# Two transformer blocks over 512 tokens with split-operand matrix products

A Trainium2 kernel in raw Bass, and a series of changes to it. Each change is traced through the code, then its result is given.

The kernel fills one instruction list per engine through `Queues.put`, and `emit` later writes the lists out with semaphore waits. Every named entry adds 1 to its engine's semaphore, or 16 to the semaphore named for a DMA, and `after` names the entries whose numbers it waits for; a wait that the engine has already made is not repeated. Operands are split into a high and a low float32r part, so that `mm3` forms each product from three matmuls into a PSUM bank. Banks and scratch slots are handed on with `take` and `free`, where `free` records the entries that the next user must wait for. Generators run by `staggered` and `in_step` interleave the scalar and vector halves of neighbouring blocks.

## The inputs

The reference program's inputs, by name, type and shape:

~~~text
x: float32 [1, 512, 1024]
mix_norm: float32 [1, 1024]
w_in: float32 [1, 1024, 4352]
b_in: float32 [1, 4352]
sinks: float32 [1, 8]
conv_w: float32 [1, 3, 512]
w_attn_branch: float32 [1, 512, 1024]
w_conv_branch: float32 [1, 512, 1024]
w_out: float32 [1, 1024, 1024]
ffn_norm: float32 [1, 1024]
w_up: float32 [1, 1024, 5632]
ffn_conv_w: float32 [1, 3, 5632]
w_down: float32 [1, 2816, 1024]
final_norm: float32 [1024]
positions_2: int32 [512]
norm_gain_2: float32 [2, 1024]
w_in_2: float32 [2, 1024, 4096]
w_out_2: float32 [2, 1024, 1024]
rel_bias_2: float32 [2, 8, 513]
final_gain_2: float32 [1024]
~~~

## The kernel

This version passes the check below. Parts that the changes do not touch are left out, as marked.

~~~python
from contextlib import ExitStack
import numpy as np
import concourse.bass as bass
from concourse import mybir
ACT = mybir.ActivationFunctionType
ALU = mybir.AluOpType
F32 = mybir.dt.float32
F32R = mybir.dt.float32r
I32 = mybir.dt.int32
AX = mybir.AxisListType
MASKED = -1e30
ROUND = float(1.5 * 2 ** 23)
WH, WL, Z = 0, 3072, 6144
XH, XL = Z, Z + 4096
QA, QB, K1A, K1B, K2, VV = Z + 8192, Z + 10240, Z + 12288, Z + 12800, Z + 13312, Z + 13824
P1H, P1L = Z + 14848, Z + 15872
MH, ML = Z + 8192, Z + 12288
AH, AL, CH, CL = Z + 16896, Z + 18944, Z + 20992, Z + 23040
GH, GL = Z + 8192, Z + 16384
AV, RVH, RVL = Z + 8192, Z + 12288, Z + 14336
YRH, YRL = AV, AV + 2048
QK = Z + 16384
P2H, P2L = Z + 21504, Z + 23168
YAH, YAL = Z + 24832, Z + 26880
R_COLS = Z + 28928
RAW, H = 0, 3072
ID = 7168
PV = 7296
PV_BIN, PV_CW, PV_FC, PV_G1, PV_G2, PV_GF, PV_GN, PV_SINK, PV_INV = 0, 34, 46, 178, 186, 194, 202, 218, 226
PV_COLS = 227
SMALL = PV + PV_COLS
COS, SIN = 7680, 8192
RB, ACC, T0 = 8704, 9216, 9728
Y = 11264
F_COLS = Y + 6760
XIN, JUNK = Y, Y + 4096
MASK, S1, P1, VF, CC, U1, CV = (Y, Y + 256, Y + 1280, Y + 3328, Y + 3840, Y + 4352, Y + 4864)
TA, TC = S1, S1 + 1024
CG, CVV, TH, TR = Y, Y + 1024, Y + 2048, Y + 2560
SB, PB, DT, HK, SG, OB, RO = (Y, Y + 1280, Y + 2560, Y + 3584, Y + 4608, Y + 5632, Y + 6144)
PARTS = [list(range(0, 8)), list(range(8, 16)), list(range(16, 22))]
RET_SLOTS = ((17, 18), (19, 20), (21, 22), (23, 24))
SLOTS = ["q1", "k1", "g0", "g1", "q2", "k2", "v4", "v5", "g2", "q3", "k3", "g3", "q4", "k4", "v6",
         "v7", "q5", "k5", "g4", "q6", "k6", "q7", "k7", "g5", "g6", "g7"]
def tall(w, c0, nk=8, k0=0):
    return [(w, [(128 * (k0 + k), 128)], c0, 128) for k in range(nk)]
def wide(w, ks, cols):
    return [(w, [(128 * k, 128)], c, 128) for k in ks for c in cols]
def qcols(ks, ts):
    out = []
    for k in ks:
        for t in ts:
            out.append(("w_in", [(128 * k, 128)], 64 * t, 64))
            out.append(("w_in", [(128 * k, 128)], 64 * (4 + t), 64))
    return out
def attn_rows(c0):
    return [("w_attn_branch", [(64 * t, 64), (64 * (4 + t), 64)], c0, 128) for t in range(4)]
def item_col(i, what):
    if i < 4:
        return {"q": 0, "k": 512, "g": 1536}[what] + 128 * i
    return {"q": 2048, "k": 2560, "g": 3584}[what] + 128 * (i - 4)
# ... lines 62 to 112 left out
class Queues:
    def __init__(self):
        self.q = {e: [] for e in ("sync", "scalar", "vector", "gpsimd", "tensor")}
        self.count = {}
        self.at = {}
    def put(self, engine, name, after, fn, sem=None, step=1):
        if name is not None:
            sem = sem or engine
            self.count[sem] = self.count.get(sem, 0) + step
            assert name not in self.at, name
            self.at[name] = (sem, self.count[sem])
        for w in after:
            assert w in self.at, (name, w)
        self.q[engine].append((name, [self.at[w] for w in after], fn, sem, step))
    def A(self, name, after, fn):
        self.put("scalar", name, after, fn)
    def V(self, name, after, fn):
        self.put("vector", name, after, fn)
    def G(self, name, after, fn):
        self.put("gpsimd", name, after, fn)
    def T(self, name, after, fn):
        self.put("tensor", name, after, fn)
    def dma(self, name, after, out, src, sem, engine="sync"):
        self.put(engine, name, after, lambda e: e.dma_start(out, src), sem=sem, step=16)
    def emit(self, engine, e, sems):
        waited = {}
        for name, waits, fn, sem, step in self.q[engine]:
            for s, v in waits:
                if waited.get(s, 0) < v:
                    e.wait_ge(sems[s], v)
                    waited[s] = v
            inst = fn(e)
            if name is not None:
                inst.then_inc(sems[sem], step)
def two_blocks_kernel(nc, w_units, consts, dmat, x, pvec, positions, rel, gain, out, stop=None):
# ... lines 148 to 151 left out
    NU = len(keys)
    ctx = ExitStack()
    with ctx:
        RA = ctx.enter_context(nc.sbuf_tensor("RA", [128, R_COLS], F32R))
        FA = ctx.enter_context(nc.sbuf_tensor("FA", [128, F_COLS], F32))
        PS = [ctx.enter_context(nc.psum_tensor(f"ps{i}", [128, 512], F32)) for i in range(8)]
        Q = Queues()
        A, V, G, T, dma = Q.A, Q.V, Q.G, Q.T, Q.dma
        def R(c, n=512, p0=0, p1=128):
            return RA[p0:p1, c:c + n]
        def Rf(c, n=512, p0=0, p1=128):
            return RA[p0:p1, c:c + n].bitcast(F32)
        def F(c, n=512, p0=0, p1=128):
            return FA[p0:p1, c:c + n]
        def steps(ap, dims):
            return bass.AP(ap.tensor, ap.offset, [list(ap.ap[0])] + dims)
        def bank(b, n=512, c=0, p0=0, p1=128):
            return PS[b][p0:p1, c:c + n]
        small_next = [SMALL]
        def columns(n):
            c = small_next[0]
            small_next[0] += n
            assert small_next[0] <= COS
            return c
        def copy(dst, src):
            return lambda eng: eng.activation(dst, src, ACT.Copy)
        def func(dst, src, f, scale=1.0, bias=0.0, accum=None):
            if accum is None:
                return lambda eng: eng.activation(dst, src, f, bias=bias, scale=scale)
            return lambda eng: eng.activation(dst, src, f, bias=bias, scale=scale, accum_out=accum)
        def tt(dst, a, b, op):
            return lambda eng: eng.tensor_tensor(dst, a, b, op)
        def sub(dst, a, b):
            return tt(dst, a, b, ALU.subtract)
        def mul(dst, a, b):
            return tt(dst, a, b, ALU.mult)
        def add(dst, a, b):
            return tt(dst, a, b, ALU.add)
        def stt(dst, a, s, b, op0, op1):
            return lambda eng: eng.scalar_tensor_tensor(dst, a, s, b, op0=op0, op1=op1)
        def ts(dst, src, s1, op0, s2=None, op1=None):
            if s2 is None:
                return lambda e: e.tensor_scalar(dst, src, s1, None, op0=op0)
            return lambda e: e.tensor_scalar(dst, src, s1, s2, op0=op0, op1=op1)
        def recip(dst, src):
            return lambda e: e.reciprocal(dst, src)
        def mmul(dst, a, b, start, stop_):
            return lambda e: e.matmul(dst, a, b, start=start, stop=stop_)
        freed, held = {}, set()
        def take(x):
            assert x not in held, x
            held.add(x)
            return freed.pop(x, [])
        def free(x, *names):
            held.discard(x)
            freed[x] = list(names)
        def in_step(chains):
            chains = [c for c in chains if c is not None]
            while chains:
                chains = [c for c in chains if next(c, 0) is None]
        def staggered(chains):
            chains = list(chains)
            for n in range(len(chains) + 1):
                if n < len(chains):
                    next(chains[n], 0)
                if n:
                    in_step([chains[n - 1]])
        later = []
        def catch_up(n):
            in_step([later.pop(0)() for _ in range(min(n, len(later)))])
        midway = []
        def at_half():
            jobs = midway[:]
            del midway[:]
            for job in jobs:
                job()
# ... lines 228 to 234 left out
        def load_to(u):
            while issued[0] <= min(u, NU - 1):
                v = issued[0]
                n = widths[v]
                dma(f"raw.{v}", [f"wl.{v - 3}"] if v >= 3 else [], F(RAW + 1024 * (v % 3), n),
                    w_units[v][:, 0:n], f"raw{v % 3}")
                issued[0] += 1
        def prepare_to(u):
            while prepared[0] <= min(u, NU - 1):
# ... lines 244 to 252 left out
                if v == f3 + 4:
                    wait.append("1s.10.1")
                A(f"wh.{v}", wait, copy(R(h, n), F(RAW + 1024 * (v % 3), n)))
                V(f"wl.{v}", [f"wh.{v}"], sub(R(l, n), F(RAW + 1024 * (v % 3), n), Rf(h, n)))
                prepared[0] += 1
                load_to(v + 3)
        def unit(key):
            u = index[key]
            prepare_to(u + 2)
            return u
        def mm3(o, sh, sl, mh, ml, start, stop_, after=(), name=None):
            T(None, after, mmul(o, sh, mh, start, False))
            T(None, [], mmul(o, sh, ml, False, False))
            T(name, [], mmul(o, sl, mh, False, stop_))
        def gemm_tall(key, b, xh, xl, nk=8, xafter=None):
            u = unit(key)
            h, l = w_slot[u]
            for k in range(nk):
                after = [f"wl.{u}"] + take(f"bank{b}") if k == 0 else []
                if xafter is not None:
                    after = after + xafter(k)
                mm3(bank(b), R(h + 128 * k, 128), R(l + 128 * k, 128), R(xh(k)), R(xl(k)),
                    k == 0, k == nk - 1, after, f"gemm.{key}" if k == nk - 1 else None)
                if k == nk // 2 - 1:
                    at_half()
        def gemm_pair(keys_, banks, xh, xl, nk=8, xafter=None):
            us = [unit(keys_[0]), index[keys_[1]]]
            for k in range(nk):
# ... lines 281 to 287 left out
                at_half()
        def gemm_wide(key, ks, banks, xh, xl, first, last, xafter):
            u = unit(key)
            h, l = w_slot[u]
# ... lines 292 to 329 left out
        def next_bank(banks):
            b = banks[ring[0] % len(banks)]
            ring[0] += 1
            return b
        tr = [0]
        def t_slot():
            s = tr[0] % 3
            tr[0] += 1
            return T0 + 512 * s, f"t{s}"
        def turn_squares(tag, src, b, after):
            for t in range(4):
                T(f"{tag}.sT" if t == 3 else None, after + ["ident"] + take(f"bank{b}") if t == 0 else [],
                  lambda e, t=t: e.transpose(bank(b, 128, 128 * t), F(src + 128 * t, 128), F(ID, 128)))
        def sum_squares(tag, b, dst):
            V(f"{tag}.ss", [f"{tag}.sT"], lambda e: e.tensor_reduce(
                F(dst, 4), bank(b).rearrange("p (t f) -> p t f", t=4), AX.X, ALU.add))
            free(f"bank{b}", f"{tag}.ss")
        def col_rstd(tag, ms, dst, tmp, after, n=4):
            A(f"{tag}.s", after, func(F(tmp, n), F(ms, n), ACT.Sqrt))
            V(f"{tag}.r", [f"{tag}.s"], recip(F(dst, n), F(tmp, n)))
            V(f"{tag}.t", [f"{tag}.r"], mul(F(tmp, n), F(ms, n), F(dst, n)))
            V(f"{tag}.u", [f"{tag}.t"], stt(F(tmp, n), F(tmp, n), -0.5, F(dst, n), ALU.mult, ALU.mult))
            V(tag, [f"{tag}.u"], stt(F(dst, n), F(tmp, n), 1.5, F(dst, n), ALU.add, ALU.mult))
        def bit_rstd(tag, ss, ms, dst, tmp, after, scale, eps, E=G):
            if ss is not None:
                E(f"{tag}.m", after, ts(F(ms, 4), F(ss, 4), scale, ALU.mult, eps, ALU.add))
                after = [f"{tag}.m"]
            y, t = F(dst, 4), F(tmp, 4)
            E(f"{tag}.b", after, lambda e: e.tensor_copy(t, F(ms, 4).bitcast(I32)))
            E(f"{tag}.c", [f"{tag}.b"], ts(t, t, -0.5, ALU.mult, float(0x5F3759DF), ALU.add))
            E(f"{tag}.d", [f"{tag}.c"], lambda e: e.tensor_copy(y.bitcast(I32), t))
            prev = f"{tag}.d"
            for n in range(3):
                last = tag if n == 2 else f"{tag}.y{n}"
                E(f"{tag}.t{n}", [prev], mul(t, F(ms, 4), y))
                if E is V:
                    V(f"{tag}.u{n}", [f"{tag}.t{n}"], stt(t, t, -0.5, y, ALU.mult, ALU.mult))
                    V(last, [f"{tag}.u{n}"], stt(y, t, 1.5, y, ALU.add, ALU.mult))
                else:
                    G(f"{tag}.u{n}", [f"{tag}.t{n}"], mul(t, t, y))
                    G(f"{tag}.v{n}", [f"{tag}.u{n}"], ts(t, t, -0.5, ALU.mult, 1.5, ALU.add))
                    G(last, [f"{tag}.v{n}"], mul(y, t, y))
                prev = last
        def spread(tag, col, b, after):
            for t in range(4):
                T(tag if t == 3 else None, after + ["ident"] + take(f"bank{b}") if t == 0 else [],
                  lambda e, t=t: e.transpose(bank(b, 128, 128 * t), F(col + t, 1).to_broadcast([128, 128]),
                                             F(ID, 128)))
        def finish():
            with nc.Block() as block:
                sems = {s: ctx.enter_context(nc.semaphore(f"s_{s}")) for s in Q.count}
                @block.sync
                def _(e):
                    Q.emit("sync", e, sems)
                    for s in sorted(Q.count):
                        if s.startswith("out") or stop:
                            e.wait_ge(sems[s], Q.count[s])
                @block.scalar
                def _(e):
                    Q.emit("scalar", e, sems)
                @block.vector
                def _(e):
                    Q.emit("vector", e, sems)
                @block.gpsimd
                def _(e):
                    Q.emit("gpsimd", e, sems)
                @block.tensor
                def _(e):
                    Q.emit("tensor", e, sems)
        dma("ident", [], F(ID, 128), consts[0], "c0")
        x_cols = x[0].rearrange("(t p) c -> p t c", t=4)
        def load_x(j):
            dma(f"x.{j}", [], steps(F(XIN + 256 * j, 256), [[1024, 4], [1, 256]]),
                x_cols[:, :, 256 * j:256 * j + 256], f"x{j}")
        load_x(0)
        dma("pvec", [], F(PV, PV_COLS), pvec, "c1")
        load_to(0)
        load_x(1)
        load_to(1)
        load_x(2)
        load_x(3)
        load_to(2)
        HB, NSINK, SS, MS, RC, TMP = columns(16), columns(8), columns(4), columns(4), columns(4), columns(4)
        SQ = columns(8)
        V("one", [], lambda e: e.memset(F(TMP, 4), 1.0))
        A("table", ["one"], func(F(RC, 4), F(TMP, 4), ACT.Exp))
        xh = lambda k: XH + 512 * k
        xl = lambda k: XL + 512 * k
        xt_bank = lambda k: (0, 5, 6, 7)[k % 4]
        def turn_x(k):
            for t in range(4):
                b = xt_bank(k)
                T(f"xT.{k}" if t == 3 else None, [f"x.{k // 2}", "ident"] + take(f"bank{b}") if t == 0 else [],
                  lambda e, t=t, b=b: e.transpose(bank(b, 128, 128 * t), F(XIN + 1024 * t + 128 * k, 128), F(ID, 128)))
        def first_operand(k):
            b, gain = xt_bank(k), F(PV + PV_G1 + k, 1)
            A(f"xh.{k}", [f"xT.{k}", "pvec"], func(R(xh(k)), bank(b), ACT.Copy, scale=gain))
            yield
            V(f"xl.{k}", [f"xh.{k}"], stt(R(xl(k)), bank(b), gain, Rf(xh(k)), ALU.mult, ALU.subtract))
        def keep_x(k):
            b = xt_bank(k)
            (V if k < 4 else A)(f"h0.{k}", [f"xl.{k}"], (lambda e: e.tensor_copy(F(H + 512 * k), bank(b))) if k < 4 else copy(F(H + 512 * k), bank(b)))
            free(f"bank{b}", f"h0.{k}")
        def square_x(half):
            for t in range(4):
                A(f"ss.{half}.{t}", [f"x.{2 * half}", f"x.{2 * half + 1}"] + [f"ss.0.{t}"] * half, func(
                    F(JUNK + 512 * t, 512), F(XIN + 1024 * t + 512 * half, 512), ACT.Square, accum=F(SQ + 4 * half + t, 1)))
        for k in range(4):
            turn_x(k)
        staggered(first_operand(k) for k in range(2))
        prepare_to(0)
        staggered(first_operand(k) for k in range(2, 4))
        for k in range(4):
            keep_x(k)
        square_x(0)
        V("nsink", ["pvec"], ts(F(NSINK, 8), F(PV + PV_SINK, 8), -1.0, ALU.mult))
        V("hb", ["pvec"], ts(F(HB, 16), F(PV + PV_BIN + 18, 16), 0.5, ALU.mult))
        def stacked_q(key, b, qa, qb, after, bias=None, scale=1.0, src=None):
            of = (lambda p: bank(b, 512, 0, p, p + 64)) if src is None else (lambda p: F(src[0], 512, p, p + 64))
            for n, (q, p) in enumerate(((qa, 0), (qb, 64))):
                f = ACT.Copy if bias is None else ACT.Identity
                bb = 0.0 if bias is None else F(bias, 1, p, p + 64)
                A(f"{key}.h{n}", after, func(R(q, 512, p, p + 64), of(p), f, scale=scale, bias=bb))
            yield
            for n, (q, p) in enumerate(((qa, 0), (qb, 64))):
                dst, hi = R(q, 512, 64 - p, 128 - p), Rf(q, 512, p, p + 64)
                if bias is None:
                    fn = stt(dst, of(p), scale, hi, ALU.mult, ALU.subtract)
                else:
                    fn = stt(dst, of(p), F(bias, 1, p, p + 64), hi, ALU.add, ALU.subtract)
                V(f"{key}.l{n}", [f"{key}.h1"], fn)
            free(f"bank{b}" if src is None else src[1], f"{key}.l1")
        def stacked_k(key, b, k1a, k1b, k2, after, bias=None):
            n = 0
            for k1, p in ((k1a, 0), (k1b, 64)):
                for d in (p, 64 - p):
                    src = bank(b, 512, 0, p, p + 64)
                    f = ACT.Copy if bias is None else ACT.Identity
                    bb = 0.0 if bias is None else F(bias, 1, p, p + 64)
                    A(f"{key}.h{n}", after, func(R(k1, 512, d, d + 64), src, f, bias=bb))
                    n += 1
            yield
            for n, (k1, p) in enumerate(((k1a, 0), (k1b, 64))):
                src = bank(b, 512, 0, p, p + 64)
                dst, hi = R(k2, 512, p, p + 64), Rf(k1, 512, p, p + 64)
                if bias is None:
                    fn = sub(dst, src, hi)
                else:
                    fn = stt(dst, src, F(bias, 1, p, p + 64), hi, ALU.add, ALU.subtract)
                V(f"{key}.l{n}", [f"{key}.h3"], fn)
            free(f"bank{b}", f"{key}.l1")
        def stacked_scores(o, q, k1, k2, head, i, k0, nk, after, name):
            p = 64 * head
            T(None, after, mmul(o, R(q + 128 * i, 128), R(k1 + k0, nk), True, False))
            T(name, [], mmul(o, R(q + 128 * i, 128, p, p + 64), R(k2 + k0, nk, p, p + 64), False, True))
        def stacked_v(key, b, dst, after):
            src = bank(b).rearrange("p (h d) -> p h d", h=8)
            d = lambda c: steps(R(dst + c, 64), [[128, 8], [1, 64]])
            return src, d(0), d(64)
        def normalise(tag, k, gain_col, ready, read, engine=V):
            t, tn = t_slot()
            V(f"{tag}.f{k}", [ready] + take(tn), stt(F(t), F(H + 512 * k), F(gain_col + k, 1), F(RB), ALU.mult, ALU.mult))
            A(f"{tag}.h{k}", [f"{tag}.f{k}", read], copy(R(xh(k)), F(t)))
            yield
            engine(f"{tag}.l{k}", [f"{tag}.h{k}"], sub(R(xl(k)), F(t), Rf(xh(k))))
            free(tn, f"{tag}.l{k}")
        NORMALISED = ([], [0, 1], [2, 3], [4, 5, 6, 7])
        qb = [1, 2, 3, 4]
        bin_ = PV + PV_BIN
        for g in range(4):
            gemm_wide(f"q.w{g}", [2 * g, 2 * g + 1], qb, xh, xl, g == 0, g == 3, lambda k: [f"xl.{k}"])
            if g == 0:
                for k in range(4, 8):
                    turn_x(k)
                square_x(1)
                V("ss", ["ss.0.3", "ss.1.3"], add(F(SS, 4), F(SQ, 4), F(SQ + 4, 4)))
                bit_rstd("rc", SS, MS, RC, TMP, ["ss"], 1.0 / 1024, 1e-5, V)
                staggered(first_operand(k) for k in range(4, 8))
                keep_x(4)
                def spread_rstd():
                    spread("rb", RC, 0, ["rc"])
                    A("rn", ["rb"], copy(F(RB), bank(0)))
                    free("bank0", "rn")
                midway.append(spread_rstd)
            if g == 1:
                for k in range(5, 8):
                    keep_x(k)
            staggered(normalise("x0", k, PV + PV_G1, "rn", f"gemm.q.w{k // 2}", (V, G)[k % 2]) for k in NORMALISED[g])
        dma("mask", ["ss.1.3", "xT.7"], F(MASK, 256), consts[1:3].rearrange("a p q -> p a q"), "c2")
        gemm_tall("k", 5, xh, xl, 8, lambda k: [f"x0.l{k}"])
        def q_evacuate(m):
            t, tn = t_slot()
            V(f"qn.{m}", ["gemm.q.w3"] + take(tn), mul(F(t), bank(qb[m]), F(RB)))
            free(f"bank{qb[m]}", f"qn.{m}")
            yield from stacked_q(f"q{m}", qb[m], QA + 512 * m, QB + 512 * m, [f"qn.{m}"], bin_ + m, src=(t, tn))
        k_split = stacked_k("k", 5, K1A, K1B, K2, ["gemm.k"], bin_ + 4)
        staggered([q_evacuate(0), q_evacuate(1), k_split, q_evacuate(2), q_evacuate(3)])
        gemm_tall("v", 6, xh, xl)
        A("vf", ["gemm.v"], func(F(VF), bank(6), ACT.Identity, bias=F(bin_ + 5, 1)))
        free("bank6", "vf")
        stages = [(n, g) for n in range(4) for g in range(2)]
        DEN, ND, RD, SE = columns(8), columns(8), columns(8), columns(8)
        small = lambda base, s, n=4: F(base + 4 * (s % 2), n)
        def a_scores(s):
            n, g = stages[s]
            k0 = 128 * max(n - 1, 0)
            nk = 128 * (n + 1) - k0
            for t in range(4):
                b = 4 + t // 2
                after = take(f"bank{b}") if t % 2 == 0 else []
                if s == 0:
                    after = after + ["k.l1", "q3.l1"]
                stacked_scores(bank(b, nk, 256 * (t % 2)), (QA, QB)[g] + 512 * t, (K1A, K1B)[g], K2, g, n,
                               k0, nk, after, f"S.{s}.{t}")
        def a_softmax(s):
            n, g = stages[s]
            nk = 256 if n else 128
            mc = MASK if n else MASK + 128
            pb = P1 + 1024 * (s % 2)
            for t in range(4):
                b = 4 + t // 2
                head = 4 * g + t
                after = [f"S.{s}.{2 * (t // 2) + 1}", "mask"] + take(f"s1.{t}")
# ... lines 553 to 557 left out
                A(f"e.{s}.{t}", [f"m.{s}.{t}"] + take(f"p1.{s % 2}.{t}"), func(
                    F(pb + 256 * t, nk), F(S1 + 256 * t, nk), ACT.Exp, scale=-1.0,
                    bias=small(ND + t, s, 1), accum=small(DEN + t, s, 1)))
                free(f"s1.{t}", f"e.{s}.{t}")
            V(f"sm.{s}", [f"m.{s}.3"], add(small(SE, s), F(PV + PV_SINK + 4 * g, 4), small(ND, s)))
            A(f"se.{s}", [f"sm.{s}"], func(small(SE, s), small(SE, s), ACT.Exp))
            yield
# ... lines 565 to 580 left out
        def a_split(s):
            n, g = stages[s]
            blocks = range(2 if n else 1)
            for j in blocks:
                A(f"pTh.{s}.{j}", [f"pT.{s}.{j}"] + take(f"pt1.{j}"), copy(R(P1H + 512 * j), bank(6 + j)))
            yield
            for j in blocks:
                V(f"pTl.{s}.{j}", [f"pTh.{s}.{j}"], sub(R(P1L + 512 * j), bank(6 + j), Rf(P1H + 512 * j)))
                free(f"bank{6 + j}", f"pTl.{s}.{j}")
        def a_values(s):
# ... lines 591 to 602 left out
        def both_halves(tag, after, head, dst):
            p, o = 64 * head, 64 - 64 * head
            A(f"{tag}.o", after, func(F(dst, 512, p, p + 64), bank(3, 512, 0, o, o + 64), ACT.Copy))
            yield
            V(tag, [f"{tag}.o"], add(F(dst, 512, p, p + 64), F(dst, 512, p, p + 64), bank(3, 512, 0, p, p + 64)))
            free("bank3", tag)
        def a_finish(s):
# ... lines 610 to 614 left out
            src = F(t, 512, p0, p1).rearrange("p (t q) -> p t q", t=4)
            A(f"ah.{s}", [f"as.{s}"], copy(d(AH), src))
            yield
            V(f"al.{s}", [f"ah.{s}"], sub(d(AL), src, d(AH).bitcast(F32)))
            free(tn, f"al.{s}")
        def a_slot(s, evacuate):
# ... lines 621 to 699 left out
        for m in range(8):
            for w, tab, col in (("ga", TA, 0), ("gc", TC, 8)):
                key = f"{w}{m}"
                b = next_bank(B8)
                gemm_tall(key, b, xh, xl)
                A(f"{w}t.{m}", [f"gemm.{key}"] + take(f"{w}{m % 2}"), func(
                    F(tab + 512 * (m % 2)), bank(b), ACT.Tanh, scale=0.5, bias=F(HB + col + m, 1)))
# ... lines 707 to 722 left out
            else:
                in_step([merge(m, ba, bc)])
        if stop == "merged":
            return finish()
        def squares(tag, m, after, acc, engine=V):
            if m == 0:
                A(f"{tag}q.0", after + take(tag), func(F(acc), F(H), ACT.Square))
                return
            t, tn = t_slot()
            A(f"{tag}q.{m}", after + take(tn), func(F(t), F(H + 512 * m), ACT.Square))
            engine(f"{tag}a.{m}", [f"{tag}q.{m}", f"{tag}q.0"] + ([f"{tag}a.{m - 1}"] if m > 1 else []),
                   add(F(acc), F(acc), F(t)))
            free(tn, f"{tag}a.{m}")
        def residual(done, b, m, gain_col, tag, xread):
            V(f"{tag}h.{m}", [done], stt(F(H + 512 * m), bank(b), 0.5, F(H + 512 * m), ALU.mult, ALU.add))
            free(f"bank{b}", f"{tag}h.{m}")
            squares(tag, m, [f"{tag}h.{m}"], ACC, G)
            gain = F(PV + gain_col + m, 1)
            A(f"{tag}g.{m}", [f"{tag}h.{m}", xread], func(R(xh(m)), F(H + 512 * m), ACT.Copy, scale=gain))
            yield
            V(f"{tag}l.{m}", [f"{tag}g.{m}"], stt(R(xl(m)), F(H + 512 * m), gain, Rf(xh(m)), ALU.mult, ALU.subtract))
        mh = lambda k: MH + 512 * k
        ml = lambda k: ML + 512 * k
        def project(tag, banks, xh, xl, nk, xafter, job):
            gemm_pair([f"{tag}0", f"{tag}1"], banks[:2], xh, xl, nk, xafter)
            later.append(lambda: job(0, banks[0]))
            later.append(lambda: job(1, banks[1]))
            for m in range(2, 8):
                gemm_tall(f"{tag}{m}", banks[m], xh, xl, nk)
                later.append(lambda m=m: job(m, banks[m]))
                catch_up(2)
        project("o", [next_bank(B8) for _ in range(8)], mh, ml, 8, lambda k: [f"ml.{k}"],
                lambda m, b: residual(f"gemm.o{m}", b, m, PV_G2, "n2", "gemm.gc7"))
        if stop == "wout":
            return finish()
        act_of = lambda j: j if j < 16 else j - 16
        def ffn_half(j, w, b, done, first=False):
            cb = (CG, CVV)[w] + 512 * (j % 2)
            nm = "gv"[w]
            tap = lambda i: F(PV + PV_FC + 3 * (j + 22 * w) + i, 1)
            u = lambda n: bank(b, n)
            tn = None
            if first:
                t, tn = t_slot()
                u = lambda n: F(t, n)
                V(f"u{nm}.{j}", [done, "rn2"] + take(tn), mul(F(t), bank(b), F(RB)))
                free(f"bank{b}", f"u{nm}.{j}")
                done = f"u{nm}.{j}"
# ... lines 771 to 775 left out
        def ffn_act(j):
# ... lines 777 to 782 left out
            V(f"ac.{j}", [f"sg.{j}", f"t0v.{j}"], mul(F(cg), F(cg), F(cv)))
            free(f"cv{j % 2}", f"ac.{j}")
            A(f"ach.{j}", [f"ac.{j}"] + (["gemm.d0.7"] if j == 16 else []), copy(R(GH + c), F(cg)))
            yield
            V(f"acl.{j}", [f"ach.{j}"], sub(R(GL + c), F(cg), Rf(GH + c)))
            free(f"cg{j % 2}", f"acl.{j}")
        def half_job(j, w, b, done, first=False):
            yield from ffn_half(j, w, b, done, first)
            if w:
                yield from ffn_act(j)
        ub = [next_bank(B8) for _ in range(4)]
        sb_, rb_ = next_bank(B8), next_bank(B8)
        raw_x = lambda k: [f"n2l.{k}"]
        for g in range(4):
            gemm_wide(f"u.w{g}", [2 * g, 2 * g + 1], ub, xh, xl, g == 0, g == 3, raw_x)
            if g == 0:
                turn_squares("n2", ACC, sb_, ["n2a.7"])
                free("n2", "n2.sT")
                sum_squares("n2", sb_, SS)
                bit_rstd("n2.rc", SS, MS, RC, TMP, ["n2.ss"], 1.0 / 1024, 1e-5, V)
            if g == 1:
                spread("n2.rb", RC, rb_, ["n2.rc"])
                A("rn2", ["n2.rb"], copy(F(RB), bank(rb_)))
                free(f"bank{rb_}", "rn2")
            staggered(normalise("x2", k, PV + PV_G2, "rn2", f"gemm.u.w{k // 2}") for k in NORMALISED[g])
        for j in range(2):
            for w in range(2):
                later.append(lambda j=j, w=w: half_job(j, w, ub[2 * j + w], "gemm.u.w3", True))
        def up_pair(j):
            for w, nm in ((0, "ug"), (1, "uv")):
                b = next_bank(B8)
                gemm_tall(f"{nm}{j}", b, xh, xl, 8, (lambda k: [f"x2.l{k}"]) if j == 2 else None)
                later.append(lambda b=b, w=w, nm=nm: half_job(j, w, b, f"gemm.{nm}{j}"))
                catch_up(2 if w == 0 and j % 2 == 0 and len(later) > 1 else 1)
        posw, t_a, t_b, t_c, t_d, t_e = (TR + 512 * i for i in range(6))
        dma("pos", ["mc.7"], F(posw).bitcast(I32), positions.rearrange("(o n) -> o n", o=1).to_broadcast([128, 512]), "c3")
        G("tr.p", ["pos"], lambda e: e.tensor_copy(F(t_a), F(posw).bitcast(I32)))
        gi = [0]
        def g_step(fn):
            prev = f"tr.{gi[0]}" if gi[0] else "tr.p"
            gi[0] += 1
            G(f"tr.{gi[0]}", [prev], fn)
        ang, hi_, lo_, acc, prod, whole = F(t_a), F(t_b), F(t_c), F(t_d), F(t_e), F(posw)
        g_step(ts(ang, ang, F(PV + PV_INV, 1), ALU.mult))
        g_step(ts(prod, ang, 4097.0, ALU.mult))
        g_step(sub(whole, prod, ang))
        g_step(sub(hi_, prod, whole))
        g_step(sub(lo_, ang, hi_))
        g_step(lambda e: e.memset(acc, 0.0))
        inv2pi = 0x28BE60DB9391054A
        pieces = [float((inv2pi >> (50 - 12 * j)) & 0xFFF) * 2.0 ** (-12 * j - 14) for j in range(5)]
        for j in (4, 3, 2, 1, 0):
            for w in (lo_, hi_):
                g_step(ts(prod, w, pieces[j], ALU.mult))
                for _ in range(2):
                    g_step(ts(whole, prod, ROUND, ALU.add, ROUND, ALU.subtract))
                    g_step(sub(prod, prod, whole))
                g_step(add(acc, acc, prod))
        g_step(ts(whole, acc, ROUND, ALU.add, ROUND, ALU.subtract))
        g_step(sub(acc, acc, whole))
        g_step(ts(prod, acc, 0.25, ALU.add))
        g_step(ts(whole, prod, ROUND, ALU.add, ROUND, ALU.subtract))
        g_step(sub(prod, prod, whole))
        trig_ready = f"tr.{gi[0]}"
        TWO_PI = 6.2831845
        def trig():
            A("cos", [trig_ready], func(F(COS), prod, ACT.Sin, scale=TWO_PI))
            A("sin.a", [trig_ready], func(F(SIN, 512, 0, 64), F(t_d, 512, 0, 64), ACT.Sin, scale=TWO_PI))
            A("sin", ["sin.a"], func(F(SIN, 512, 64, 128), F(t_d, 512, 64, 128), ACT.Sin, scale=-TWO_PI))
        gh = lambda j: GH + 512 * act_of(j)
        gl = lambda j: GL + 512 * act_of(j)
        def down(part, m, b):
            V(f"d{part}h.{m}", [f"gemm.d{part}.{m}"], stt(F(H + 512 * m), bank(b), 0.5, F(H + 512 * m), ALU.mult, ALU.add))
            free(f"bank{b}", f"d{part}h.{m}")
# ... lines 857 to 874 left out
        GG, GF2 = columns(8), columns(8)
        V("gg", ["pvec"], mul(F(GG, 8), F(PV + PV_GF, 8), F(PV + PV_GN, 8)))
        V("gf2", ["pvec"], mul(F(GF2, 8), F(PV + PV_GF, 8), F(PV + PV_GF, 8)))
        def final_1(m, b):
            V(f"fh.{m}", [f"gemm.d2.{m}"], stt(F(H + 512 * m), bank(b), 0.5, F(H + 512 * m), ALU.mult, ALU.add))
            free(f"bank{b}", f"fh.{m}")
            t, tn = (ACC, "f1") if m == 0 else t_slot()
            A(f"f1q.{m}", [f"fh.{m}"] + take(tn), func(F(t), F(H + 512 * m), ACT.Square))
            gain = F(GG + m, 1)
            A(f"fg.{m}", [f"fh.{m}", "gg", "gemm.uv21"], func(R(xh(m)), F(H + 512 * m), ACT.Copy, scale=gain))
            yield
            if m == 0:
                V("f2a.0", ["f1q.0", "gf2", "sin"], ts(F(SG), F(ACC), F(GF2, 1), ALU.mult))
            else:
                G(f"f1a.{m}", [f"f1q.{m}", "f2a.0"] + ([f"f1a.{m - 1}"] if m > 1 else []), add(F(ACC), F(ACC), F(t)))
                V(f"f2a.{m}", [f"f1q.{m}", f"f2a.{m - 1}"], stt(F(SG), F(t), F(GF2 + m, 1), F(SG), ALU.mult, ALU.add))
                free(tn, f"f1a.{m}", f"f2a.{m}")
            V(f"fl.{m}", [f"fg.{m}"], stt(R(xl(m)), F(H + 512 * m), gain, Rf(xh(m)), ALU.mult, ALU.subtract))
        free("f1", "n2.sT")
        project("d2.", [next_bank(B8) for _ in range(8)], lambda k: gh(16 + k), lambda k: gl(16 + k), 6,
# ... lines 895 to 904 left out
        for l in range(2):
            pre = str(l)
            gcol = GG if l == 0 else PV + PV_GN + 8
            xready = (lambda k: [f"fl.{k}"]) if l == 0 else (lambda k: [f"n3l.{k}"])
            rcol = R12 if l == 0 else RC
            for g in range(4):
                token_major(f"{l}v{g}", [2 * g, 2 * g + 1], [(t, 0) for t in range(4)], 512,
                            g == 0, g == 3, xready)
                if g == 0 and l == 0:
                    turn_squares("f1", ACC, 4, ["f1a.7"])
                    free("f1", "f1.sT")
                    turn_squares("f2", SG, 5, ["f2a.7"])
                    sum_squares("f1", 4, SS)
                    sum_squares("f2", 5, SS2)
                    V("f1.ms", ["f1.ss"], ts(F(MS, 4), F(SS, 4), 1.0 / 1024, ALU.mult, 1e-5, ALU.add))
                    V("f2.a", ["f2.ss"], ts(F(MS2, 4), F(SS2, 4), 1.0 / 1024, ALU.mult))
                    V("f2.b", ["f1.ms"], ts(F(RC2, 4), F(MS, 4), eps, ALU.mult))
                    V("f2.ms", ["f2.a", "f2.b"], add(F(MS2, 4), F(MS2, 4), F(RC2, 4)))
                    bit_rstd("0rcol", None, MS2, R12, TMP, ["f2.ms"], None, None, V)
                    bit_rstd("f1.rc", None, MS, RC, TMP2, ["f1.ms"], None, None)
                if g == 0 and l == 1:
                    turn_squares("n3", ACC, 4, ["n3a.7"])
                    free("n3", "n3.sT")
                    free("acc", "n3.sT")
                    sum_squares("n3", 4, SS)
                    bit_rstd("1rcol", SS, MS, RC, TMP, ["n3.ss"], 1.0 / 1024, eps, V)
                if g == 1:
                    spread(f"{pre}rb", rcol, 4, [f"{pre}rcol"])
                    A(f"{pre}rn", [f"{pre}rb"], copy(F(RB), bank(4)))
                    free("bank4", f"{pre}rn")
                if g == 2 and l == 0:
                    spread("r1b", RC, 5, ["f1.rc"])
                staggered(normalise(f"{pre}x", k, gcol, f"{pre}rn", f"gemm.{l}v{k // 2}") for k in NORMALISED[g])
                if g == 2 and l == 0:
                    A("r1", ["r1b"], copy(F(OB), bank(5)))
                    free("bank5", "r1")
                if g >= 2:
                    for k in range(4 * g - 8, 4 * g - 4):
                        if l == 0:
                            hk = F(H + 512 * k)
                            G(f"z.{k}", [f"f1q.{k}", f"0x.f{k}"], ts(hk, hk, F(PV + PV_GF + k, 1), ALU.mult))
                            G(f"x1.{k}", ["r1", f"z.{k}"], mul(hk, hk, F(OB)))
            if l == 0:
                free("ob", "x1.7")
            normed = lambda k: [f"{pre}x.l{k}"]
            gemm_tall(f"{l}q0", 6, xh, xl, 8, normed)
            for t in range(4):
                src, dh, dl = stacked_v("av", t, AV + 1024 * t, [])
                rc = F(rcol + t, 1)
                A(f"{pre}avh.{t}", [f"gemm.{l}v3", f"{pre}rcol"], func(dh, src, ACT.Copy, scale=rc))
                V(f"{pre}avl.{t}", [f"{pre}avh.{t}"], stt(dl, src, rc, dh.bitcast(F32), ALU.mult, ALU.subtract))
                free(f"bank{t}", f"{pre}avl.{t}")
            def item_cols(i):
                base = QK + 2560 * (i % 2)
                return [base + 512 * n for n in range(5)]
            def evac_qk(i, w, b, key):
                cols = item_cols(i)
                after = [f"gemm.{key}"]
                room = take(f"qk{i % 2}{w}")
                if i < 4:
                    if w == "q":
                        yield from stacked_q(key, b, cols[0], cols[1], after + room, scale=0.125)
                    else:
                        yield from stacked_k(key, b, cols[2], cols[3], cols[4], after + room)
                    return
                h, lo = cols[0:2] if w == "q" else cols[2:4]
# ... lines 971 to 978 left out
                yield
                A(f"{key}.h", [f"{key}.f"] + room, copy(R(h), F(t)))
                yield
                (G if w == "q" else V)(f"{key}.l", [f"{key}.h"], sub(R(lo), F(t), Rf(h)))
                free(tn, f"{key}.l")
            def evac_gate(i, b, key):
                t, tn = t_slot()
                A(f"{key}.t", [f"gemm.{key}"] + take(tn), func(F(t), bank(b), ACT.Tanh, scale=0.5))
                yield
                V(f"{pre}gt.{i}", [f"{key}.t"] + take(f"sg{i % 2}"), stt(
                    F(SG + 512 * (i % 2)), F(t), 1.0, bank(b), ALU.add, ALU.mult))
                free(f"bank{b}", f"{pre}gt.{i}")
                free(tn, f"{pre}gt.{i}")
            def load_head(h):
                if h < 8:
                    src = bass.AP(rel.tensor, rel.offset + (l * 8 + h) * 768 + 129, [[1, 128], [1, 512]])
                    dma(f"{pre}hk.{h}", take(f"hk{h % 2}") + ["sin"], F(HK + 512 * (h % 2)), src, f"hk{h % 2}")
                else:
                    dma(f"{pre}D.{h}", take(f"dt{h % 2}") + ["sin"], F(DT + 512 * (h % 2)), dmat[h - 8], f"dt{h % 2}")
            def half_scores(h, half):
                item = h // 2 if h < 8 else h - 4
                cols = item_cols(item)
                for n, i in enumerate(((3, 0), (2, 1))[half]):
# ... lines 1002 to 1008 left out
                    else:
                        after = after + [f"{l}q{item}.l", f"{l}k{item}.l"]
                        j = 3 - i
                        mm3(bank(b, w), R(cols[2] + 128 * j, 128), R(cols[3] + 128 * j, 128),
                            R(cols[0] + 128 * j, w), R(cols[1] + 128 * j, w), True, True, after, name)
                if half == 1 and (h % 2 == 1 or h >= 8):
                    free(f"qk{item % 2}q", f"{pre}s.{h}.1")
                    free(f"qk{item % 2}k", f"{pre}s.{h}.1")
            def half_soft(h, half):
                pair = ((3, 0), (2, 1))[half]
                for n, i in enumerate(pair):
# ... lines 1020 to 1040 left out
                    A(f"{pre}e.{h}.{i}", [f"{pre}M.{h}.{i}"] + take(f"pb{i}"), func(
                        F(pc, w), F(sc, w), ACT.Exp, scale=-1.0, bias=nm, accum=F(DE + i, 1)))
                    free(f"sb{i}", f"{pre}e.{h}.{i}")
                yield
# ... lines 1045 to 1113 left out
                        def split():
                            A(f"{pre}yh.{p}", [f"{pre}yg.{p}"], copy(R(YAH + 512 * p), F(t)))
                            G(f"{pre}yl.{p}", [f"{pre}yh.{p}"], sub(R(YAL + 512 * p), F(t), Rf(YAH + 512 * p)))
                            free(tn, f"{pre}yl.{p}")
# ... lines 1118 to 1140 left out
                    def split():
                        A(f"{pre}yh.{i}", [f"{pre}yg.{i}", f"{pre}o.7"], copy(R(YRH + 512 * n), F(t)))
                        V(f"{pre}yl.{i}", [f"{pre}yh.{i}"], sub(R(YRL + 512 * n), F(t), Rf(YRH + 512 * n)))
                        free(tn, f"{pre}yl.{i}")
# ... lines 1145 to 1210 left out
                    def evacuate(name=name, i=i, b=b, key=key):
                        yield from evac_gate(i, b, key) if name[0] == "g" else evac_qk(i, name[0], b, key)
# ... lines 1213 to 1268 left out
            FS = columns(12)
            FG = RAW
# ... lines 1271 to 1386 left out
def kernel(**inputs):
# ... lines 1388 to 1391 left out
    args = [nc.dram_tensor(n, v.shape, mybir.dt.from_np(v.dtype), kind="ExternalInput").ap()
            for n, v in arrays.items()]
    args.append(nc.dram_tensor("out0", (1, 512, 1024), F32, kind="ExternalOutput").ap())
# ... lines 1395 to 1398 left out
~~~

## The check

Each version is built for the chip and then run in the instruction-level simulator with its race detector on. The run must end, and the outputs must be finite and agree with the reference within bounds. A version can fail by a data race (a PSUM bank conflict among them), a semaphore race, a deadlock, NaN or inf, wrong values, a read of memory that it has not written, or a refusal by the build. The simulator fills memory that was never written with NaN and refuses most reads of bytes that still belong to an earlier tile.

## Change 1, to the kernel above

~~~diff
--- before.py
+++ after.py
@@ -428,7 +428,7 @@
             V(f"xl.{k}", [f"xh.{k}"], stt(R(xl(k)), bank(b), gain, Rf(xh(k)), ALU.mult, ALU.subtract))
         def keep_x(k):
             b = xt_bank(k)
-            (V if k < 4 else A)(f"h0.{k}", [f"xl.{k}"], (lambda e: e.tensor_copy(F(H + 512 * k), bank(b))) if k < 4 else copy(F(H + 512 * k), bank(b)))
+            A(f"h0.{k}", [f"xl.{k}"], copy(F(H + 512 * k), bank(b)))
             free(f"bank{b}", f"h0.{k}")
         def square_x(half):
             for t in range(4):
~~~

`keep_x` now queues the copy from the bank into `H` on the scalar engine for all eight `k`, where the first four copies ran on the vector engine. Two things are to be checked: whether `x0.f{k}`, which waits for `rn`, runs after the scalar engine's `h0.{k}` has written `H`, and whether `turn_x` overwrites a bank only after `xl.{k}` and `h0.{k}` have read it.

`keep_x(0)` to `keep_x(3)` are called ahead of `square_x(0)`, and `keep_x(4)` frees bank 0 before `spread_rstd` takes it and queues `rn`. `put` asserts that each awaited name exists, so `rn` is queued inside the `g == 1` call of `gemm_wide`, after `h0.4` and before `h0.5`. Each scalar entry adds 1, and the Trainium skill (PSUM — Partial Sum Buffer) calls that queue strict FIFO. A wait for the number of `rn` therefore includes `h0.0` to `h0.4`, which covers `x0.f0` to `x0.f4`. For k = 5, 6, 7 the vector queue has already passed `x0.l0`, whose wait on `x0.h0` names a scalar entry queued behind `h0.7`.

`turn_x(4)` to `turn_x(7)` take banks 0, 5, 6 and 7, and `take` returns `h0.0` to `h0.3`. The first of the four transposes carries that wait and the other three follow it on the tensor queue. `h0.{k}` waits for `xl.{k}`, which waits for `xh.{k}`, so the copy is the bank's last reader and no two engines read the bank at once.

Verdict: it passes the check.

Result: the version passed the check.

## Change 2, to the kernel above

~~~diff
--- before.py
+++ after.py
@@ -522,9 +522,9 @@
             V(f"qn.{m}", ["gemm.q.w3"] + take(tn), mul(F(t), bank(qb[m]), F(RB)))
             free(f"bank{qb[m]}", f"qn.{m}")
             yield from stacked_q(f"q{m}", qb[m], QA + 512 * m, QB + 512 * m, [f"qn.{m}"], bin_ + m, src=(t, tn))
-        k_split = stacked_k("k", 5, K1A, K1B, K2, ["gemm.k"], bin_ + 4)
-        staggered([q_evacuate(0), q_evacuate(1), k_split, q_evacuate(2), q_evacuate(3)])
+        staggered(q_evacuate(m) for m in range(4))
         gemm_tall("v", 6, xh, xl)
+        in_step([stacked_k("k", 5, K1A, K1B, K2, ["gemm.k"], bin_ + 4)])
         A("vf", ["gemm.v"], func(F(VF), bank(6), ACT.Identity, bias=F(bin_ + 5, 1)))
         free("bank6", "vf")
         stages = [(n, g) for n in range(4) for g in range(2)]
~~~

The `stacked_k` chain leaves the `staggered` list of `q_evacuate` chains and is run by `in_step` after `gemm_tall("v", 6, xh, xl)`. Two things are to be checked: whether bank 5 keeps the result of `gemm.k` until `k.l1` has read it, and whether the first `a_scores` stage waits for every write of `K1A`, `K1B`, `K2`, `QA` and `QB`.

`gemm_tall("k", 5, ...)` takes bank 5, which puts it in `held`. The next printed release of it is the last line of `stacked_k`, `free(f"bank{b}", f"{key}.l1")`, and `take` asserts against a second taker until then. `gemm_tall("v", 6, xh, xl)` writes bank 6, and the `q_evacuate` chains read banks 1 to 4. `k.h0` to `k.h3` wait for `gemm.k`, and `k.l0` and `k.l1` wait for `k.h3`, so scalar and vector use bank 5 in turn. The next taker, in the printed lines `a_scores` at t = 2, gets `k.l1` as its wait. Bank 5 holds its result throughout.

At s = 0 every t adds `["k.l1", "q3.l1"]`. On the vector queue `k.l1` now follows `q3.l1`, so its number includes the `l0` and `l1` entries of all four q chains and `k.l0`. It waits for `k.h3`, which stands on the scalar queue behind all q `h` entries and is the last of the four writes to `K1A` and `K1B`. All five operands are complete, and stage 1 follows on the same tensor queue.

Verdict: it passes the check.

Result: the version passed the check.

## Change 3, on top of change 2

~~~diff
--- before.py
+++ after.py
@@ -428,12 +428,12 @@
             V(f"xl.{k}", [f"xh.{k}"], stt(R(xl(k)), bank(b), gain, Rf(xh(k)), ALU.mult, ALU.subtract))
         def keep_x(k):
             b = xt_bank(k)
-            (V if k < 4 else A)(f"h0.{k}", [f"xl.{k}"], (lambda e: e.tensor_copy(F(H + 512 * k), bank(b))) if k < 4 else copy(F(H + 512 * k), bank(b)))
-            free(f"bank{b}", f"h0.{k}")
+            A(f"h0.{k}", [f"xT.{k}"], copy(F(H + 512 * k), bank(b)))
+            free(f"bank{b}", f"xl.{k}", f"h0.{k}")
         def square_x(half):
             for t in range(4):
-                A(f"ss.{half}.{t}", [f"x.{2 * half}", f"x.{2 * half + 1}"] + [f"ss.0.{t}"] * half, func(
-                    F(JUNK + 512 * t, 512), F(XIN + 1024 * t + 512 * half, 512), ACT.Square, accum=F(SQ + 4 * half + t, 1)))
+                A(f"ss.{half}.{t}", [f"x.{2 * half}", f"x.{2 * half + 1}"] , func(
+                    F(JUNK, 512), F(XIN + 1024 * t + 512 * half, 512), ACT.Square, accum=F(SQ + 4 * half + t, 1)))
         for k in range(4):
             turn_x(k)
         staggered(first_operand(k) for k in range(2))
@@ -486,14 +486,13 @@
             src = bank(b).rearrange("p (h d) -> p h d", h=8)
             d = lambda c: steps(R(dst + c, 64), [[128, 8], [1, 64]])
             return src, d(0), d(64)
-        def normalise(tag, k, gain_col, ready, read, engine=V):
+        def normalise(tag, k, gain_col, read):
             t, tn = t_slot()
-            V(f"{tag}.f{k}", [ready] + take(tn), stt(F(t), F(H + 512 * k), F(gain_col + k, 1), F(RB), ALU.mult, ALU.mult))
+            V(f"{tag}.f{k}", take(tn), stt(F(t), F(H + 512 * k), F(gain_col + k, 1), F(RB), ALU.mult, ALU.mult))
             A(f"{tag}.h{k}", [f"{tag}.f{k}", read], copy(R(xh(k)), F(t)))
             yield
-            engine(f"{tag}.l{k}", [f"{tag}.h{k}"], sub(R(xl(k)), F(t), Rf(xh(k))))
+            V(f"{tag}.l{k}", [f"{tag}.h{k}"], sub(R(xl(k)), F(t), Rf(xh(k))))
             free(tn, f"{tag}.l{k}")
-        NORMALISED = ([], [0, 1], [2, 3], [4, 5, 6, 7])
         qb = [1, 2, 3, 4]
         bin_ = PV + PV_BIN
         for g in range(4):
@@ -501,20 +500,20 @@
             if g == 0:
                 for k in range(4, 8):
                     turn_x(k)
+                staggered(first_operand(k) for k in range(4, 8))
+                for k in range(4, 8):
+                    keep_x(k)
                 square_x(1)
                 V("ss", ["ss.0.3", "ss.1.3"], add(F(SS, 4), F(SQ, 4), F(SQ + 4, 4)))
                 bit_rstd("rc", SS, MS, RC, TMP, ["ss"], 1.0 / 1024, 1e-5, V)
-                staggered(first_operand(k) for k in range(4, 8))
-                keep_x(4)
-                def spread_rstd():
-                    spread("rb", RC, 0, ["rc"])
-                    A("rn", ["rb"], copy(F(RB), bank(0)))
-                    free("bank0", "rn")
-                midway.append(spread_rstd)
             if g == 1:
-                for k in range(5, 8):
-                    keep_x(k)
-            staggered(normalise("x0", k, PV + PV_G1, "rn", f"gemm.q.w{k // 2}", (V, G)[k % 2]) for k in NORMALISED[g])
+                spread("rb", RC, 0, ["rc"])
+                A("rn", ["rb"], copy(F(RB), bank(0)))
+                free("bank0", "rn")
+            if g >= 2:
+                if g == 2:
+                    V("rnv", ["rn"], lambda e: e.tensor_copy(F(TMP, 1), F(RC, 1)))
+                staggered(normalise("x0", k, PV + PV_G1, f"gemm.q.w{k // 2}") for k in range(4 * g - 8, 4 * g - 4))
         dma("mask", ["ss.1.3", "xT.7"], F(MASK, 256), consts[1:3].rearrange("a p q -> p a q"), "c2")
         gemm_tall("k", 5, xh, xl, 8, lambda k: [f"x0.l{k}"])
         def q_evacuate(m):
@@ -804,7 +803,8 @@
                 spread("n2.rb", RC, rb_, ["n2.rc"])
                 A("rn2", ["n2.rb"], copy(F(RB), bank(rb_)))
                 free(f"bank{rb_}", "rn2")
-            staggered(normalise("x2", k, PV + PV_G2, "rn2", f"gemm.u.w{k // 2}") for k in NORMALISED[g])
+            if g >= 2:
+                staggered(normalise("x2", k, PV + PV_G2, f"gemm.u.w{k // 2}") for k in range(4 * g - 8, 4 * g - 4))
         for j in range(2):
             for w in range(2):
                 later.append(lambda j=j, w=w: half_job(j, w, ub[2 * j + w], "gemm.u.w3", True))
@@ -934,11 +934,11 @@
                     free("bank4", f"{pre}rn")
                 if g == 2 and l == 0:
                     spread("r1b", RC, 5, ["f1.rc"])
-                staggered(normalise(f"{pre}x", k, gcol, f"{pre}rn", f"gemm.{l}v{k // 2}") for k in NORMALISED[g])
-                if g == 2 and l == 0:
-                    A("r1", ["r1b"], copy(F(OB), bank(5)))
-                    free("bank5", "r1")
                 if g >= 2:
+                    staggered(normalise(f"{pre}x", k, gcol, f"gemm.{l}v{k // 2}") for k in range(4 * g - 8, 4 * g - 4))
+                    if g == 2 and l == 0:
+                        A("r1", ["r1b"], copy(F(OB), bank(5)))
+                        free("bank5", "r1")
                     for k in range(4 * g - 8, 4 * g - 4):
                         if l == 0:
                             hk = F(H + 512 * k)
~~~

`h0.{k}` now waits only for `xT.{k}`, all squares share one `JUNK` block, and `normalise` loses its `ready` wait, runs in two groups of four and gets `rnv` before `x0`. Two things are to be checked: whether the vector engine is past `rn`, `rn2` and `{pre}rn` whenever `{tag}.f{k}` reads `RB`, and whether the successive `ACT.Square` writes to `JUNK` are ordered.

For `x0`, `rnv` waits for `rn` on the vector queue ahead of the first `x0.f{k}`, so those reads of `RB` come after its write. The reads for `x2` and `{pre}x` stand far behind the point that fails first. The eight squares all write `F(JUNK, 512)` and wait only for `x.{k}` DMAs, so within each group of four nothing orders one behind another. That is a second fault, but `square_x(0)` is queued after `keep_x(0)` to `keep_x(3)`.

The third place is bank 0. `xh.0` reads it on the scalar engine, then `xl.0` reads it on the vector engine after waiting for `xh.0`. The scalar queue goes on to `xh.1`, `wh.0`, `xh.2`, `xh.3` and `h0.0`. `h0.0` names only `xT.0`, already awaited by `xh.0`, so `emit` gives it no wait, and nothing holds it behind `xl.0`. Putting `xl.{k}` in `free` binds the next transpose, not this copy.

Both reads cover 128 partitions of one bank. The Trainium skill (PSUM — Partial Sum Buffer) counts two reads by different engines in one bank and quadrant as a collision that can corrupt data.

Verdict: it fails with a data race.

Result: the version failed with a data race.

~~~text
PsumBankConflict: PSUM bank conflict (core 0): Activation READ(ps0) and the earlier DVE READ(ps0) both use PSUM bank 0, partitions 0-31, and nothing orders them: the earlier instruction is DVE instruction #2 and engine Activation is only synchronized with DVE instructions through #1. Two engines may not access one 2048-byte PSUM bank within the same 32-partition quadrant at the same time, reads included and whether or not their bytes overlap (here partitions 0-127 on DVE and 0-127 on Activation): the bank is one single-ported RAM per partition and the hardware does not arbitrate. On trn2 the NEFF runs to completion and NRT reports TRAINIUM_NC_ERROR_TYPE_PSUM_COLLISION (NRT_EXEC_COMPLETED_WITH_ERR, code 1004), a colliding read can return corrupted data and a colliding Activation or DVE write is mostly dropped; measured for every pairing of a PE write, an Activation read or write and a DVE read or write in one block, clean across quadrants and across banks. Order the two with a semaphore wait, or put them on different banks. (neuron-cc's scheduler fences such pairs, in a pass concourse does not run; Tile serializes the accesses to each PSUM bank.)
[cut]
~~~

## Change 4, on top of change 2

~~~diff
--- before.py
+++ after.py
@@ -428,7 +428,7 @@
             V(f"xl.{k}", [f"xh.{k}"], stt(R(xl(k)), bank(b), gain, Rf(xh(k)), ALU.mult, ALU.subtract))
         def keep_x(k):
             b = xt_bank(k)
-            (V if k < 4 else A)(f"h0.{k}", [f"xl.{k}"], (lambda e: e.tensor_copy(F(H + 512 * k), bank(b))) if k < 4 else copy(F(H + 512 * k), bank(b)))
+            A(f"h0.{k}", [f"xl.{k}"], copy(F(H + 512 * k), bank(b)))
             free(f"bank{b}", f"h0.{k}")
         def square_x(half):
             for t in range(4):
@@ -486,14 +486,13 @@
             src = bank(b).rearrange("p (h d) -> p h d", h=8)
             d = lambda c: steps(R(dst + c, 64), [[128, 8], [1, 64]])
             return src, d(0), d(64)
-        def normalise(tag, k, gain_col, ready, read, engine=V):
+        def normalise(tag, k, gain_col, ready, read):
             t, tn = t_slot()
             V(f"{tag}.f{k}", [ready] + take(tn), stt(F(t), F(H + 512 * k), F(gain_col + k, 1), F(RB), ALU.mult, ALU.mult))
             A(f"{tag}.h{k}", [f"{tag}.f{k}", read], copy(R(xh(k)), F(t)))
             yield
-            engine(f"{tag}.l{k}", [f"{tag}.h{k}"], sub(R(xl(k)), F(t), Rf(xh(k))))
+            V(f"{tag}.l{k}", [f"{tag}.h{k}"], sub(R(xl(k)), F(t), Rf(xh(k))))
             free(tn, f"{tag}.l{k}")
-        NORMALISED = ([], [0, 1], [2, 3], [4, 5, 6, 7])
         qb = [1, 2, 3, 4]
         bin_ = PV + PV_BIN
         for g in range(4):
@@ -501,20 +500,18 @@
             if g == 0:
                 for k in range(4, 8):
                     turn_x(k)
+                staggered(first_operand(k) for k in range(4, 8))
+                for k in range(4, 8):
+                    keep_x(k)
                 square_x(1)
                 V("ss", ["ss.0.3", "ss.1.3"], add(F(SS, 4), F(SQ, 4), F(SQ + 4, 4)))
                 bit_rstd("rc", SS, MS, RC, TMP, ["ss"], 1.0 / 1024, 1e-5, V)
-                staggered(first_operand(k) for k in range(4, 8))
-                keep_x(4)
-                def spread_rstd():
-                    spread("rb", RC, 0, ["rc"])
-                    A("rn", ["rb"], copy(F(RB), bank(0)))
-                    free("bank0", "rn")
-                midway.append(spread_rstd)
             if g == 1:
-                for k in range(5, 8):
-                    keep_x(k)
-            staggered(normalise("x0", k, PV + PV_G1, "rn", f"gemm.q.w{k // 2}", (V, G)[k % 2]) for k in NORMALISED[g])
+                spread("rb", RC, 0, ["rc"])
+                A("rn", ["rb"], copy(F(RB), bank(0)))
+                free("bank0", "rn")
+            if g >= 2:
+                staggered(normalise("x0", k, PV + PV_G1, "rn", f"gemm.q.w{k // 2}") for k in range(4 * g - 8, 4 * g - 4))
         dma("mask", ["ss.1.3", "xT.7"], F(MASK, 256), consts[1:3].rearrange("a p q -> p a q"), "c2")
         gemm_tall("k", 5, xh, xl, 8, lambda k: [f"x0.l{k}"])
         def q_evacuate(m):
@@ -804,7 +801,8 @@
                 spread("n2.rb", RC, rb_, ["n2.rc"])
                 A("rn2", ["n2.rb"], copy(F(RB), bank(rb_)))
                 free(f"bank{rb_}", "rn2")
-            staggered(normalise("x2", k, PV + PV_G2, "rn2", f"gemm.u.w{k // 2}") for k in NORMALISED[g])
+            if g >= 2:
+                staggered(normalise("x2", k, PV + PV_G2, "rn2", f"gemm.u.w{k // 2}") for k in range(4 * g - 8, 4 * g - 4))
         for j in range(2):
             for w in range(2):
                 later.append(lambda j=j, w=w: half_job(j, w, ub[2 * j + w], "gemm.u.w3", True))
@@ -934,11 +932,11 @@
                     free("bank4", f"{pre}rn")
                 if g == 2 and l == 0:
                     spread("r1b", RC, 5, ["f1.rc"])
-                staggered(normalise(f"{pre}x", k, gcol, f"{pre}rn", f"gemm.{l}v{k // 2}") for k in NORMALISED[g])
-                if g == 2 and l == 0:
-                    A("r1", ["r1b"], copy(F(OB), bank(5)))
-                    free("bank5", "r1")
                 if g >= 2:
+                    staggered(normalise(f"{pre}x", k, gcol, f"{pre}rn", f"gemm.{l}v{k // 2}") for k in range(4 * g - 8, 4 * g - 4))
+                    if g == 2 and l == 0:
+                        A("r1", ["r1b"], copy(F(OB), bank(5)))
+                        free("bank5", "r1")
                     for k in range(4 * g - 8, 4 * g - 4):
                         if l == 0:
                             hk = F(H + 512 * k)
~~~

All `keep_x` copies move to the scalar engine, `normalise` runs as two groups of four with every subtraction on the vector engine, and `spread("rb", ...)` is queued at `g == 1`. Two things are to be checked: whether `rn` orders `x0.f{k}` after every `h0.{k}` write to `H`, and whether `{tag}.h{k}` and `{tag}.l{k}` overwrite `xh(k)` and `xl(k)` only after their last raw read.

On the scalar queue `h0.0` to `h0.3` stand before `square_x(0)`, and `h0.4` to `h0.7` now stand before `square_x(1)`, all within setup and `g == 0`. `rn` is queued at `g == 1`, after `spread("rb", RC, 0, ["rc"])` has taken bank 0, which `keep_x(4)` freed. All eight copies therefore have smaller scalar numbers than `rn`. `x0.f{k}` waits for the number of `rn`, and that count contains the increments of all eight, so each block of `H` is written before it is read.

Block k is multiplied raw by the call with g = k // 2, whose list is `[2 * g, 2 * g + 1]`. `x0.h{k}` waits for `gemm.q.w{k // 2}`: calls 0 and 1 for the group at `g == 2`, calls 2 and 3 for the group at `g == 3`, each already queued. `x0.f{k}`, which it also awaits, follows `xl.{k}` on the vector queue, so that read of the raw `xh(k)` is covered too. `x0.l{k}` waits for `x0.h{k}`, and `x2` and `{pre}x` pass the same `k // 2` call as `read`. No raw operand is lost.

Verdict: it passes the check.

Result: the version passed the check.

## Change 5, on top of change 4

~~~diff
--- before.py
+++ after.py
@@ -428,7 +428,7 @@
             V(f"xl.{k}", [f"xh.{k}"], stt(R(xl(k)), bank(b), gain, Rf(xh(k)), ALU.mult, ALU.subtract))
         def keep_x(k):
             b = xt_bank(k)
-            A(f"h0.{k}", [f"xl.{k}"], copy(F(H + 512 * k), bank(b)))
+            (V if k < 4 else A)(f"h0.{k}", [f"xl.{k}"], (lambda e: e.tensor_copy(F(H + 512 * k), bank(b))) if k < 4 else copy(F(H + 512 * k), bank(b)))
             free(f"bank{b}", f"h0.{k}")
         def square_x(half):
             for t in range(4):
~~~

`keep_x` queues its copy into `H` as a vector `tensor_copy` for `k < 4` and keeps the scalar copy for the other four. Two things are to be checked: whether the wait of `x0.f{k}` on `rn` also covers the vector engine's own `h0.0` to `h0.3`, and whether `turn_x(4)` to `turn_x(7)` wait for those copies before writing their banks.

`h0.0` to `h0.3` are vector entries queued before `square_x(0)`, while `ss` and the `bit_rstd` entries come later, at `g == 0`. `rc.m` waits for `ss`, a vector entry with a larger number than `h0.3`, so the vector engine itself has waited for its four copies before it goes on. The path through `rn` says the same: `rn` waits for `rb` on the tensor engine, `rb` waits for `rc`, and the number of `rc` includes the four increments. `h0.4` to `h0.7` are scalar entries ahead of `rn`. Every `x0.f{k}` waits for `rn`, so all eight blocks of `H` are covered.

`free(f"bank{b}", f"h0.{k}")` records the copy by name, and `put` looks up its engine in `self.at`. `turn_x(4)` to `turn_x(7)` take banks 0, 5, 6 and 7 and so wait on the vector semaphore for `h0.0` to `h0.3`. Each copy waits for `xl.{k}`, which waits for `xh.{k}`, so all three reads end before the first transpose writes, and scalar and vector never read the bank at once.

Verdict: it passes the check.

Result: the version passed the check.

## Change 6, on top of change 4

~~~diff
--- before.py
+++ after.py
@@ -432,8 +432,8 @@
             free(f"bank{b}", f"h0.{k}")
         def square_x(half):
             for t in range(4):
-                A(f"ss.{half}.{t}", [f"x.{2 * half}", f"x.{2 * half + 1}"] + [f"ss.0.{t}"] * half, func(
-                    F(JUNK + 512 * t, 512), F(XIN + 1024 * t + 512 * half, 512), ACT.Square, accum=F(SQ + 4 * half + t, 1)))
+                A(f"ss.{half}.{t}", [f"x.{2 * half}", f"x.{2 * half + 1}"] , func(
+                    F(JUNK, 512), F(XIN + 1024 * t + 512 * half, 512), ACT.Square, accum=F(SQ + 4 * half + t, 1)))
         for k in range(4):
             turn_x(k)
         staggered(first_operand(k) for k in range(2))
~~~

Every `ACT.Square` of `square_x` now writes its elementwise result to the same 512 columns at `JUNK`, and the second half no longer waits for `ss.0.{t}`. Two things are to be checked: whether `ss`, waiting for `ss.0.3` and `ss.1.3`, reads `SQ` after all eight accumulator outputs, and whether the eight writes to `F(JUNK, 512)` are ordered against one another.

`ss` names `ss.0.3` and `ss.1.3`. The eight squares are queued in order on the scalar engine, each adding 1, and `ss.1.3` has the largest number of them. The wait for that number takes all eight increments. The accumulator outputs go to eight separate columns, `F(SQ + 4 * half + t, 1)`, so `ss` reads complete sums.

The elementwise outputs now meet in one block of 512 columns at `JUNK`. `ss.0.0` waits for the DMAs `x.0` and `x.1`. `ss.0.1` names the same two, which `emit` has already recorded in `waited`, so it is issued with no wait at all. Its own queue's last indirect guarantee is older: `h0.3` waits for `xl.3`, which waited for `xh.3`. The four copies and `ss.0.0` after `xh.3` are not covered.

`ss.0.1` therefore writes the columns of `ss.0.0` with no semaphore between the two writes, and queue position does not count as completion. `ss` uses only the accumulators, so no sum takes a value from `JUNK`; the race detector's rule is what breaks.

Verdict: it fails with a data race.

Result: the version failed with a data race.

~~~text
RaceCondition: Single-core race (core 0)
WRITE(FA) without proper synchronization with prior op WRITE(FA) which is Activation instruction #11, but this WRITE is only synchronized with Activation instructions through #6.
Prior Instruction I-547 : ACT Activation wait:S[s_x1]>=16 out=[dt.float32@FA_set+15360:[[18024, 128], [1, 512]], dt.float32@FA_set+7563:[[18024, 128], [1, 1]]] in=[dt.float32@FA_set+11264:[[18024, 128], [1, 512]], 0, 1, 0] func=ActivationFunctionType.Square  update:S[s_scalar]++1
Current Instruction I-548 : ACT Activation out=[dt.float32@FA_set+15360:[[18024, 128], [1, 512]], dt.float32@FA_set+7564:[[18024, 128], [1, 1]]] in=[dt.float32@FA_set+12288:[[18024, 128], [1, 512]], 0, 1, 0] func=ActivationFunctionType.Square  update:S[s_scalar]++1
~~~

## Change 7, on top of change 4

~~~diff
--- before.py
+++ after.py
@@ -519,9 +519,9 @@
             V(f"qn.{m}", ["gemm.q.w3"] + take(tn), mul(F(t), bank(qb[m]), F(RB)))
             free(f"bank{qb[m]}", f"qn.{m}")
             yield from stacked_q(f"q{m}", qb[m], QA + 512 * m, QB + 512 * m, [f"qn.{m}"], bin_ + m, src=(t, tn))
-        staggered(q_evacuate(m) for m in range(4))
+        k_split = stacked_k("k", 5, K1A, K1B, K2, ["gemm.k"], bin_ + 4)
+        staggered([q_evacuate(0), q_evacuate(1), k_split, q_evacuate(2), q_evacuate(3)])
         gemm_tall("v", 6, xh, xl)
-        in_step([stacked_k("k", 5, K1A, K1B, K2, ["gemm.k"], bin_ + 4)])
         A("vf", ["gemm.v"], func(F(VF), bank(6), ACT.Identity, bias=F(bin_ + 5, 1)))
         free("bank6", "vf")
         stages = [(n, g) for n in range(4) for g in range(2)]
~~~

The `stacked_k` chain moves from after `gemm_tall("v", 6, xh, xl)` into the `staggered` list, between `q_evacuate(1)` and `q_evacuate(2)`. Two things are to be checked: whether each `t_slot` buffer is freed by its `q_evacuate` chain before another takes it, and whether the waits on `k.l1` and `q3.l1` still cover all operands of the first `a_scores` stage.

`staggered` starts chain n and then finishes chain n - 1. The order is: start q0, start q1, finish q0, start k, finish q1, start q2, finish k, start q3, finish q2, finish q3. The k chain reads bank 5 and takes no scratch slot, so at most two of the three slots are held. The fourth q chain comes round to the slot of q0, and `take(tn)` gives it `q0.l1`. That entry waits for `q0.h1`, so the scalar reads `q0.h0` and `q0.h1` and both vector reads of the slot precede `qn.3`.

On the vector queue `q3.l1` is now the last of these entries, behind `k.l0`, `k.l1` and the `l` entries of q0 to q2. It waits for `q3.h1`, the last scalar entry of the list, behind `k.h0` to `k.h3` and every other q `h` entry. Each s = 0 score names `k.l1` and `q3.l1`, and the larger number includes all writes of `QA`, `QB`, `K1A`, `K1B` and `K2`. The next `take` of bank 5 also returns `k.l1`.

Verdict: it passes the check.

Result: the version passed the check.
